# A change to a kernel

A Trainium2 kernel in raw Bass. Each change is traced through the code before it is run; then its result is given, and at the end why.

## The inputs

From the reference program:

~~~python
D_MODEL = 1024
BATCH = 1
SEQ = 128
DEPTH = 1
DEC_BATCH = 1
DEC_SEQ = 1024
PAST_LEN = 256
GRID_W = 64
CONV_W = D_MODEL // 2
DN_HEADS = 4
DK = 128
DV = 128
QK_W = DN_HEADS * DK
V_W = DN_HEADS * DV
D_MIX = CONV_W + V_W
D_FF = ((8 * D_MODEL // 3 + 127) // 128) * 128
CHUNK = 64
EPS = 1e-6
IN_COLS = 3 * CONV_W + 2 * QK_W + 2 * V_W + 4 * DN_HEADS
kernel_name = "hybrid_conv_gdn_diffusion_step"
_drawn_inputs = setup_inputs
def setup_inputs(seed: int = 0) -> dict:
    key = jax.random.key(seed)
    ks = jax.random.split(key, 24)
    nrm = lambda k, shape, s: jax.random.normal(k, shape, jnp.float32) * s
    dt = jnp.exp(jax.random.uniform(ks[10], (DEPTH, 2, DN_HEADS), jnp.float32,
                                    np.log(1e-3), np.log(1e-1)))
    return {
        "x_prompt": nrm(ks[0], (BATCH, SEQ, D_MODEL), 1.0),
        "x_sample": nrm(ks[1], (DEC_BATCH, DEC_SEQ, D_MODEL), 1.0),
        "state_deltanet": nrm(ks[2], (DEC_BATCH, DEPTH, 2, DN_HEADS, DK, DV), 0.3),
        "c": nrm(ks[3], (DEC_BATCH, D_MODEL), 1.0),
        "c_ctx": nrm(ks[4], (D_MODEL,), 1.0),
        "w_ada": nrm(ks[5], (DEPTH, D_MODEL, 6 * D_MODEL), 0.5 * D_MODEL ** -0.5),
        "b_ada": nrm(ks[6], (DEPTH, 6 * D_MODEL), 0.02),
        "norm1_w": 1.0 + nrm(ks[7], (DEPTH, D_MODEL), 0.02),
        "w_in": nrm(ks[8], (DEPTH, D_MODEL, IN_COLS), D_MODEL ** -0.5),
        "conv_a_w": nrm(ks[9], (DEPTH, 3, CONV_W), 0.5),
        "qkv_conv_w": nrm(ks[11], (DEPTH, 3, 2 * QK_W + V_W), 0.5),
        "a_log": jnp.log(jax.random.uniform(ks[12], (DEPTH, 2, DN_HEADS), jnp.float32, 1.0, 16.0)),
        "dt_bias": dt + jnp.log(-jnp.expm1(-dt)),
        "o_norm_w": 1.0 + nrm(ks[13], (DEPTH, DV), 0.02),
        "w_out": nrm(ks[14], (DEPTH, D_MIX, D_MODEL), D_MIX ** -0.5),
        "norm2_w": 1.0 + nrm(ks[15], (DEPTH, D_MODEL), 0.02),
        "w_up": nrm(ks[16], (DEPTH, D_MODEL, 2 * D_FF), D_MODEL ** -0.5),
        "ffn_conv_w": nrm(ks[17], (DEPTH, 3, 3, D_FF), 1.0 / 3.0),
        "w_down": nrm(ks[18], (DEPTH, D_FF, D_MODEL), D_FF ** -0.5),
        "final_norm_w": 1.0 + nrm(ks[19], (D_MODEL,), 0.02),
    }
def setup_inputs(seed=0):
    import zlib
    import numpy as np
    out = dict(_drawn_inputs(seed))
    spreads = {}
    factors = {'state_deltanet': 2.838, 'o_norm_w': 22.394, 'norm2_w': 8.0, 'final_norm_w': 8.153}
    for name, (base, spread) in spreads.items():
        noise = np.random.default_rng([zlib.crc32(name.encode()), seed]).standard_normal(out[name].shape)
        drawn = base * np.exp(spread * noise) if base else spread * noise
        out[name] = __import__('jax').numpy.asarray(drawn.astype(out[name].dtype))
    for name, factor in factors.items():
        out[name] = (out[name] * factor).astype(out[name].dtype)
    return out
~~~

## The kernel

This version passes the check below. Parts that the changes do not touch are left out, as marked.

~~~python
import numpy as np
import concourse.bass as bass
from concourse import mybir
from concourse.alu_op_type import AluOpType as ALU
F32 = mybir.dt.float32
F32R = mybir.dt.float32r
I32 = mybir.dt.int32
ACT = mybir.ActivationFunctionType
P = 128
D = 1024
KT = D // P
LAT, CTX = 1024, 128
T = LAT + CTX
TW = 384
NT = T // TW
GRID = 64
ROWS = LAT // GRID
H = 4
TT_ = T // P
# ... lines 20 to 35 left out
N_QKV, N_AB, N_CONV, N_GATE = 12, 1, 12, 4
N_Z = N_QKV + N_AB + N_CONV + N_GATE
N_OUT = 8
GROUPS = 5
# ... lines 40 to 42 left out
U_OUT = N_Z
U_FFN = U_OUT + N_OUT
U_TAIL = U_FFN + 1 + 12 * GROUPS
N_SPLIT = U_TAIL + 5
B_FFN = U_FFN
B_TAIL = B_FFN + 1 + 16 * GROUPS
# ... lines 49 to 68 left out
class Tally:
    def __init__(self, sem):
        self.sem, self.n, self.i, self.per, self.n0 = sem, 0, None, 0, 0
    def inc(self, ins):
        ins.then_inc(self.sem, 1)
        self.n += 1
        return self.n
    def value(self, n=None):
        n = self.n if n is None else n
        return n if self.i is None else self.i * self.per + n
# ... lines 79 to 84 left out
def build(nc, const, preds, xT, s0, wts, y_out, s_out, yc_d, g_d):
# ... lines 86 to 88 left out
    def place(name, shape, dt, off=None):
        n = 4
        for s in shape[1:]:
            n *= s
        if off is None:
            off = at[0]
            at[0] += (n + 31) // 32 * 32
        return nc.alloc_sbuf_tensor_at(name, shape, dt, offset=off)
# ... lines 97 to 103 left out
    onw = place("onw", [P, 1], F32)
# ... lines 105 to 107 left out
    wH = place("wH", [P, 2, D], F32R)
    wL = place("wL", [P, 2, D], F32R)
    R0 = at[0]
    def blk(n):
        return R0 + n * BLK
    assert blk(35) < 229344
    hH = place("hH", [P, KT, T], F32R, blk(0))
    hL = place("hL", [P, KT, T], F32R, blk(8))
    X = place("X", [P, KT, T], F32, blk(16))
    QKV = place("QKV", [P, 12, T], F32, blk(16))
# ... lines 118 to 123 stand in the diff
    ccb = place("ccb", [P, T], F32, blk(31))
# ... lines 125 to 130 stand in the diff
    def tail_place(name, shape, dt=F32):
        n = 4
        for s in shape[1:]:
            n *= s
        o = off[0]
        off[0] += n
        assert off[0] <= 229344, name
        return place(name, shape, dt, o)
# ... lines 139 to 146 left out
    def dplace(name, shape):
# ... lines 148 to 152 left out
            doff[0] += n
            return place(name, shape, F32, o)
        return tail_place(name, shape)
# ... lines 156 to 173 stand in the diff
    G = place("G", [P, GS + ZC], F32, blk(32))
    fa = place("fa", [P, 2, T], F32, blk(32) + ((GS + ZC) * 4 + 31) // 32 * 32)
# ... lines 176 to 181 stand in the diff
    ps = nc.alloc_psum_tensor("ps", [P, 8, 512], F32)
    def mat(name):
        k = C_MAT + MATS.index(name) * P
        return cst[:, k:k + P]
    def pred(level, upper):
        return prd[:, 2 * level + upper, :]
    def bank3(side, n):
# ... lines 189 to 197 stand in the diff
    side_free = [s["side_free0"], s["side_free1"]]
    dot = [0]
    def plain(eng):
# ... lines 201 to 208 left out
    def units(eng, lo, hi, body):
        n = (hi - lo) // 4
        if n > 1:
            with eng.Fori(0, n) as i:
                for u in range(4):
                    body(i * 4 + (lo + u), lo + u, i)
        else:
            n = 0
        for w in range(lo + 4 * n, hi):
            body(w, w, 0)
    def landed(w4, i):
        return (i + (w4 // RAW + 1)) * 16
    ORDER = {
# ... lines 222 to 228 left out
    STEP, N_STEP = {}, {}
    for e, order in ORDER.items():
        for scan in (False, True):
# ... lines 232 to 234 left out
    SEM = {(e, scan): s[("scan_" if scan else "pre_") + e] for e in ORDER for scan in (False, True)
           if N_STEP[e, scan]}
    with nc.Block() as block:
        @block.sync
        def _(sp):
            sp.dma_start(cst[:], const).then_inc(s["cst_in"], 16)
            def load(w, w4, i):
                sp.dma_start(raw[:, w4 % RAW, :], wts[w]).then_inc(raw_in[w4 % RAW], 16)
            for w in range(RAW):
                load(w, w, 0)
            sp.dma_start(X[:, 0:4, :], xT[:, 0:4, :]).then_inc(s["x_in"], 16)
            def after_ada(w, w4, i):
                sp.wait_ge(s["ada_used"], w - RAW + 1)
                load(w, w4, i)
            def after_split(w, w4, i):
                sp.wait_ge(s["wl_ready"], w - RAW - N_ADA + 1)
                load(w, w4, i)
# ... lines 252 to 281 stand in the diff
                    scan = name.isupper()
                    if scan not in parts:
                        continue
                    t = tile if scan else (tile[0], tile[1] + 1)
                    for d in range(2):
                        def after(e, of, dd, back=0):
# ... lines 288 to 290 left out
                            eng.wait_ge(SEM[e, of.isupper()], t[0] * n + ((t[1] - back) * n + STEP[e, of, dd]))
                        stage(name, d, t, after).then_inc(SEM[me, scan], 1)
# ... lines 293 to 318 left out
        def small(k):
            first = ps[:, k, 0:1]
# ... lines 321 to 348 left out
                    return gp.tensor_tensor(b["QD"][:], b["QE"][:], b["qkv"][:, 0:H, :], ALU.mult)
                after("act", "at", d)
                return gp.tensor_tensor(b["AT"][:], b["AT"][:], bh(mat(("OU", "OL")[d])), ALU.mult)
# ... lines 352 to 357 left out
        def delta_act(act):
# ... lines 359 to 362 left out
            def stage(name, d, t, after):
# ... lines 364 to 375 left out
                if name in ("e1", "e2"):
                    r, scale, f = (b["R1"], -1.0, GE) if name == "e1" else (b["R2"], 1.0, NG)
# ... lines 378 to 423 left out
                    return V.tensor_tensor(b["R1"][:], heads(P0), bh(mat(f"E{d}")), ALU.add)
                if name == "g2":
                    after("dve", "pt", d, 1)
                    return V.tensor_tensor(b["R2"][:], heads(P0), bh(mat(f"I{d}")), ALU.add)
# ... lines 428 to 431 left out
                    return V.tensor_tensor(b["A"][:], heads(P1), b["R1"][:], ALU.mult)
# ... lines 433 to 436 left out
                    return V.tensor_tensor(b["PT"][:], heads(P0), b["R2"][:], ALU.mult)
# ... lines 438 to 440 left out
                    return V.tensor_tensor(b["AT32"][:], heads(P1), bh(mat("D32")), ALU.mult)
# ... lines 442 to 446 left out
                    return V.tensor_tensor(b["T"][:], b["X"][:], bh(cst[:, k:k + Q]), ALU.mult)
                if name == "t1":
                    after("dve", "t0", d)
                    return V.tensor_tensor(b["T"][:], b["T"][:], bh(cst[:, C_SUB:C_SUB + Q]), ALU.add)
# ... lines 451 to 465 left out
                    return V.tensor_tensor(blocks(b["TT"][:]), spread(b["Tt"][:]), mask4("D32"), ALU.mult)
# ... lines 467 to 483 left out
                    return V.tensor_tensor(b["TT"][:], b["TT"][:], heads(P1), ALU.add)
# ... lines 485 to 498 left out
                    return V.tensor_tensor(b["vnew"][r], b["U"][r], heads(S1)[r], ALU.subtract)
# ... lines 500 to 520 left out
        def delta_pe(pe):
            M = nc.tensor.matmul
# ... lines 523 to 618 left out
        def _(pool):
            pool.dma_start(X[:, 4:8, :], xT[:, 4:8, :]).then_inc(s["x_in1"], 16)
            pool.dma_start(prd[:], preds).then_inc(s["prd_in"], 16)
            def low(u, u4):
                pool.wait_ge(s["wh_ready"], u + 1)
                nc.gpsimd.tensor_tensor(wL[:, u4 % 2, :], raw[:, u4 % RAW, :],
                                        wH[:, u4 % 2, :].bitcast(F32), ALU.subtract).then_inc(s["wl_ready"], 1)
            low(0, 0)
            low(1, 1)
            units(pool, 2, U_CONV + 2, lambda u, u4, i: low(u, u4))
            for j in range(4):
# ... lines 630 to 637 stand in the diff
                pool.wait_ge(side_free[w % 2], w // 2 + 1)
# ... lines 639 to 648 stand in the diff
                pool.wait_ge(s["pH_ready"], cnt)
                nc.gpsimd.tensor_tensor(pL[:, slot, :], fa[:, f % 2, :], pH[:, slot, :].bitcast(F32),
                                        ALU.subtract).then_inc(s["pL_ready"], 1)
            low(U_FFN + 2, U_FFN + 2)
# ... lines 653 to 666 left out
        def _(act):
# ... lines 668 to 672 left out
            last.then_inc(s["act_step"], 1)
            def ada_rows(m):
# ... lines 675 to 677 left out
                for j in range(2):
                    last = A(modrow[:, m % 2, 512 * j:512 * j + 512], ps[0:2, 4 + 2 * (m % 2) + j, :], ACT.Copy)
# ... lines 680 to 696 stand in the diff
                act.wait_ge(s["act_step"], astep.value())
                A(rs[:], rs[:], ACT.Exp, scale=-0.5).then_inc(s["rstd_ready"], 1)
            def norm_high(k, ubuf, shift):
                act.wait_ge(s["mod_ready"], 2)
                for b in range(KT):
                    act.wait_ge(s["u_ready"], 8 * k + b + 1)
# ... lines 703 to 711 stand in the diff
            def high(u, u4, i, done=None):
                act.wait_ge(raw_in[u4 % RAW], landed(u4 + N_ADA, i))
                A(wH[:, u4 % 2, :], raw[:, u4 % RAW, :], ACT.Copy).then_inc(s["wh_ready"], 1)
            high(0, 0, 0)
# ... lines 716 to 741 left out
            def norm_qk(n):
                act.wait_ge(s["qkv_done"], N_QKV)
                if n:
                    act.wait_ge(s["qm_done"], n)
                A(qn[:], QKV[:, n, :], ACT.Square).then_inc(s["qs_ready"], 1)
                for j in range(NT):
                    act.wait_ge(s["qs_done"], NT * n + (j + 1 if j < 1 else NT))
                    A(qn[:, j * TW:j * TW + TW], ps[:, 6 + (NT * n + j) % 2, 0:TW], ACT.Ln,
                      bias=biases[:, 0:1]).then_inc(s["qs_read"], 1)
                act.wait_ge(s["qs_read"], NT * n + NT)
                A(qn[:], qn[:], ACT.Exp, scale=-0.5, bias=(biases[:, 1:2] if n < H else 0.0)).then_inc(s["qr_ready"], 1)
            b = N_QKV
            act.wait_ge(s["blk_done"], b + 1)
# ... lines 755 to 757 left out
            last.then_inc(side_free[b % 2], 1)
            for j in range(4):
                for k in range(3):
                    b = U_CONV + 3 * j + k
                    act.wait_ge(s["blk_done"], b + 1)
# ... lines 763 to 780 stand in the diff
                    last = A(tb[:, n * TW:n * TW + TW], bank3(b % 2, n), ACT.Tanh, scale=0.5)
                last.then_inc(s["tanh_done"], 1)
            act.wait_ge(s["abt_ready"], 1)
            act.wait_ge(s["tanh_done"], N_QKV + N_GATE)
            act.wait_ge(side_free[(N_Z - 1) % 2], (N_Z - 1) // 2 + 1)
            ab = ps[:, 6, 0:TT_ * 16].rearrange("p (t c) -> p t c", c=16)
            A(gA[:], ab[:, :, 0:8], ACT.Exp, scale=-1.0).then_inc(s["g_act"], 1)
            act.wait_ge(s["g_dve"], 2)
            A(gL[:], gA[:], ACT.Ln)
            A(gC[:], gC[:], ACT.Exp, scale=-1.0).then_inc(s["g_act"], 1)
            act.wait_ge(s["g_act"], 2)
            A(gC[:], gC[:], ACT.Ln, bias=biases[:, 2:3])
            A(cst[:, C_ALOG:C_ALOG + 8], cst[:, C_ALOG:C_ALOG + 8], ACT.Exp).then_inc(s["g_act"], 1)
            act.wait_ge(s["g_pe"], 1)
# ... lines 795 to 799 left out
            act.wait_ge(s["g_dve"], 5)
            A(field(GG), gp(0), ACT.Copy)
            A(field(NG), gp(0), ACT.Copy, scale=-1.0)
            A(v4(gB), gp(0), ACT.Exp)
            A(field(KE), gp(1), ACT.Exp)
# ... lines 805 to 832 stand in the diff
            act.wait_ge(s["ffn_init"], 1)
            def gt_block(f, side):
                if not isinstance(f, int) or f:
                    act.wait_ge(s["fc_done"], f)
                evac_rows(side, gs, gc, 1).then_inc(side_free[side], 1)
            def gelu(f, f4):
                act.wait_ge(s["fc_done"], f + 1)
                A(fa[:, f4 % 2, :], fa[:, f4 % 2, :], ACT.Gelu_apprx_tanh).then_inc(s["gelu_done"], 1)
            def p_high(f, f4, slot, side, nfree):
                act.wait_ge(side_free[side], nfree)
                A(pH[:, slot, :], fa[:, f4 % 2, :], ACT.Copy).then_inc(s["pH_ready"], 1)
# ... lines 844 to 846 left out
            with act.Fori(0, GROUPS) as g:
# ... lines 848 to 856 left out
                for j in range(4):
                    act.wait_ge(s["blk_done"], g * 16 + (b0 + 8 + 2 * j + 2))
                    high(g * 12 + (ub0 + 8 + j + 2), ub0 + 8 + j + 2, g * 3)
            f0 = 4 * GROUPS
            act.wait_ge(s["blk_done"], B_TAIL + 1)
# ... lines 862 to 864 left out
            act.wait_ge(s["blk_done"], B_TAIL + 2)
            high(U_TAIL + 3, U_TAIL + 3, 0)
            p_high(f0, f0, 0, (B_TAIL + 1) % 2, (B_TAIL + 1) // 2 + 1)
            gelu(f0 + 1, f0 + 1)
# ... lines 869 to 875 stand in the diff
            V.memset(biases[:, 0:1], EPS)
            V.memset(biases[:, 1:2], -0.5 * float(np.log(P)))
# ... lines 878 to 880 left out
            V.tensor_scalar(onw[:], cst[:, C_ON:C_ON + 1], 0.5, None, ALU.mult).then_inc(s["oz"], 1)
            dve.wait_ge(s["act_step"], 1)
# ... lines 883 to 899 left out
            def norm_apply(k, scl, ubuf, rs, shift):
                dve.wait_ge(s["rstd_ready"], k + 1)
                def u_of(b):
# ... lines 903 to 907 left out
                    last.then_inc(s["u_ready"], 1)
                u_of(0)
                for b in range(KT):
                    if b + 1 < KT:
                        u_of(b + 1)
                    dve.wait_ge(s["hH_ready"], 8 * k + b + 1)
                    dve.wait_ge(s["u_ready"], 8 * k + b + 1)
                    for which, (lo, hi) in enumerate(((0, LAT), (LAT, T))):
                        last = V.scalar_tensor_tensor(hL[:, b, lo:hi], ubuf[:, b % 2, lo:hi],
# ... lines 917 to 922 stand in the diff
            norm_apply(0, sc1, ub, rstd, 0)
            add_bias(2, 6, 3)
            scale_of(sc2, 4, C_N2)
            dve.wait_ge(s["hL_ready"], 8)
# ... lines 927 to 929 left out
            step = Tally(s["dve_step"])
# ... lines 931 to 942 left out
            def qkv_block(b, b4, chain):
# ... lines 944 to 951 left out
                src = (lambda t: t[:]) if isinstance(b, int) else (lambda t: t[:].unsqueeze(1))
                V.scalar_tensor_tensor(dst, src(tb), 1.0, src(acc), ALU.add, ALU.mult).then_inc(s["qkv_done"], 1)
# ... lines 954 to 961 left out
            def norm_qk(b):
                n = b - B_NORM - 1
                if 0 <= n < 2 * H:
                    dve.wait_ge(s["qr_ready"], n + 1)
                    V.tensor_tensor(QKV[:, n, :], QKV[:, n, :], qn[:], ALU.mult).then_inc(s["qm_done"], 1)
            for j in range(4):
# ... lines 968 to 973 left out
                dve.wait_ge(s["conv_done"], N_QKV + j)
                per = TW // GRID
                for n in range(NT):
                    rows = min(per, ROWS - n * per)
                    V.tensor_tensor(zs[:, n * per:n * per + rows, 1:GRID + 1],
                                    bank3(b % 2, n)[:, 0:rows * GRID].rearrange("p (r c) -> p r c", c=GRID),
                                    ccb[:, n * TW:n * TW + rows * GRID].rearrange("p (r c) -> p r c", c=GRID), ALU.mult)
                V.tensor_tensor(zc[:, 1:CTX + 1], bank3(b % 2, NT - 1)[:, TW - CTX:TW], ccb[:, LAT:T],
                                ALU.mult).then_inc(side_free[b % 2], 1)
                dve.wait_ge(side_free[b % 2], b // 2 + 1)
# ... lines 984 to 991 stand in the diff
                for n in range(NT):
                    last = V.tensor_tensor(ccb[:, n * TW:n * TW + TW], bank3(b % 2, n), acc[:, n * TW:n * TW + TW],
                                           ALU.mult)
                last.then_inc(side_free[b % 2], 1)
                norm_qk(b)
            for g in range(N_GATE):
                b = U_GATE + g
                dve.wait_ge(s["tanh_done"], N_QKV + g + 1)
                if g:
                    dve.wait_ge(s["gate_out"], 16 * g)
# ... lines 1002 to 1010 left out
            V.tensor_tensor(gB[:], ab[:, :, 8:16], b8(C_DTB), ALU.add).then_inc(s["g_dve"], 1)
            dve.wait_ge(s["g_dve"], 1)
            V.scalar_tensor_tensor(gC[:], gB[:], -1.0, gB[:], ALU.mult, ALU.max)
            V.tensor_scalar(gA[:], gA[:], 1.0, None, ALU.add).then_inc(s["g_dve"], 1)
# ... lines 1015 to 1017 left out
            V.scalar_tensor_tensor(la[:], gB[:], 0.0, gC[:], ALU.max, ALU.add).then_inc(s["g_dve"], 1)
            dve.wait_ge(s["g_dve"], 3)
            V.scalar_tensor_tensor(la[:], la[:], -1.0, b8(C_ALOG), ALU.mult, ALU.mult).then_inc(s["g_dve"], 1)
            dve.wait_ge(s["g_dve"], 4)
# ... lines 1022 to 1024 left out
            V.tensor_copy(field(BT), v4(gA)).then_inc(s["g_dve"], 1)
            dve.wait_ge(s["g_act"], 4)
            V.tensor_tensor(field(BG), v4(gA), v4(gB), ALU.mult)
            V.tensor_tensor(field(GE), field(GG), v4(gL), ALU.subtract).then_inc(s["sc_tab"], 1)
            dve.wait_ge(s["gate_out"], 16 * N_GATE)
            V.memset(oT[:], 0.0).then_inc(s["oz"], 1)
# ... lines 1031 to 1044 stand in the diff
                for n in range(NT):
                    lo, hi = n * TW, min((n + 1) * TW, LAT)
                    last = V.scalar_tensor_tensor(xs(lo, hi), bank3(side, n)[:, 0:hi - lo], mod[:, gate * 8 + ob, 0:1],
# ... lines 1048 to 1050 left out
                last.then_inc(side_free[side], 1)
            dve.wait_ge(s["x2_in"], 16)
            for ob in range(KT):
# ... lines 1054 to 1059 stand in the diff
            V.memset(G[:], 0.0).then_inc(s["ffn_init"], 1)
            gs = G[:, 0:GS].rearrange("p (r c) -> p r c", c=GRID + 2)
            gc = G[:, GS:GS + ZC]
            fch = Tally(s["dve_step"])
            fch.n = step.n
            def conv9(f, f4, side, nfree):
                dve.wait_ge(side_free[side], nfree)
# ... lines 1067 to 1070 left out
                first = True
                for dy in range(3):
                    for dx in range(3):
                        src = gs[:, dy:dy + ROWS, dx:dx + GRID]
                        if first:
                            V.tensor_scalar(dst, src, w(3 * dy + dx), None, ALU.mult) if dy != 1 else None
                            last = V.tensor_scalar(dctx, gc[:, 0:CTX], w(3), None, ALU.mult)
                            first = False
# ... lines 1079 to 1115 left out
            dve.wait_ge(s["pL_ready"], f0)
            conv9(f0 + 1, f0 + 1, B_TAIL % 2, B_TAIL // 2 + 1)
            product(f0, f0, (B_TAIL + 1) % 2, B_TAIL + 2)
            product(f0 + 1, f0 + 1, (B_TAIL + 2) % 2, B_TAIL + 3)
            for ob in range(KT):
# ... lines 1121 to 1126 stand in the diff
                if b >= 2:
                    dve.wait_ge(s[f"y_out{b % 2}"], 16 * (b // 2))
                V.scalar_tensor_tensor(yb[:, b % 2, :], X[:, b, :], cst[:, C_NF + b:C_NF + b + 1], rstd3[:],
                                       ALU.mult, ALU.mult).then_inc(s["y_ready"], 1)
        @block.tensor
        def _(pe):
            M = nc.tensor.matmul
# ... lines 1134 to 1141 left out
            def turn(m):
                pe.wait_ge(s["modrow_ready"], m + 1)
                for b in range(KT):
# ... lines 1145 to 1198 stand in the diff
                if n or j == 2 or not isinstance(base, int):
                    pe.wait_ge(s["qs_read"], base * NT + (m - 1))
                M(ps[:, 6 + m % 2, 0:TW], mat("ones"), qn[:, j * TW:j * TW + TW], start=True,
                  stop=True).then_inc(s["qs_done"], 1)
# ... lines 1203 to 1207 left out
            units(pe, B_NORM + 1 + 2 * H, N_Z, lambda u, u4, i: model_block(u, u4, (u4 % 2, i * 2 + u4 // 2), no_wait))
# ... lines 1209 to 1212 left out
            last.then_inc(s["abt_ready"], 1)
            pe.wait_ge(s["g_dve"], 4)
# ... lines 1215 to 1218 left out
            for k in range(2):
                last = M(ps[:, 7, 144 + 72 * k:216 + 72 * k], mat(f"CB{k}"), la[:].rearrange("p t c -> p (t c)"),
                         start=True, stop=True)
# ... lines 1222 to 1263 stand in the diff
    from concourse.bass_utils import run_bass_kernel_spmd
    f = lambda a: np.asarray(a, dtype=np.float32)
    cols = lambda a: f(a).reshape(-1, P).T
# ... lines 1267 to 1273 left out
    xT = np.ascontiguousarray(tok.T.reshape(KT, P, T).transpose(1, 0, 2))
# ... lines 1275 to 1281 left out
    blk = lambda lo: unit(wi[:, lo:lo + P])
# ... lines 1283 to 1304 left out
    ins = {"const": const, "preds": preds.reshape(P, -1, Q), "xT": xT, "s0": s0, "wts": wts}
    dts = {"preds": I32}
# ... lines 1307 to 1313 stand in the diff
    yt = r["y"].transpose(1, 0, 2).reshape(D, T).T
    return (np.ascontiguousarray(yt[LAT:])[None], np.ascontiguousarray(yt[:LAT])[None],
            np.ascontiguousarray(r["st"].transpose(1, 2, 0, 3))[None, None])
~~~

## The check

Each version is built for the chip and then run in the instruction-level simulator with its race detector on. The run must end, and the outputs must be finite and agree with the reference within bounds. A version can fail by a data race, a semaphore race, a deadlock, NaN or inf, wrong values, a read of memory that it has not written, or a refusal by the build. The simulator fills memory that was never written with NaN and refuses most reads of bytes that still belong to an earlier tile.

## Change 1, to the kernel above

~~~diff
--- before.py
+++ after.py
@@ -118,6 +118,7 @@
     sq = place("sq", [P, 2, T], F32, blk(28))
     rstd = place("rstd", [P, T], F32, blk(30))
     ub = place("ub", [P, 2, T], F32, blk(31))
+    ss = place("ss", [P, T], F32, blk(34))
     ZS, ZC = ROWS * (GRID + 2), CTX + 2
     zp = place("zp", [P, ZS + ZC], F32, blk(28))
     acc = place("acc", [P, T], F32, blk(30))
@@ -125,6 +126,8 @@
     tb = place("tb", [P, T], F32, blk(32))
     abT = place("abT", [2 * 2 * H, T], F32, blk(33))
     modrow = place("modrow", [2, 2, D], F32, blk(33))
+    ycH = place("ycH", [P, T], F32R, blk(32))
+    ycL = place("ycL", [P, T], F32R, blk(31))
     qn = place("qn", [P, T], F32, blk(34))
     oT = place("oT", [P, H, T], F32, blk(28))
     off = [blk(32)]
@@ -156,18 +159,19 @@
     for d in range(2):
         b = {}
         b["qkv"] = dplace(f"dqkv{d}", [P, 12, P])
-        for nm in ("R1", "R2", "A", "AT", "AT32", "TT", "kbg", "ke", "QD", "PT", "U", "W", "vnew", "Sa", "Sb"):
+        for nm in ("R1", "R2", "A", "AT", "AT32", "TT", "kbg", "ke", "QD", "PT", "U", "W", "vnew"):
             b[nm] = dplace(f"{nm}{d}", [P, H, P])
+        for nm in ("Sa", "Sb"):
+            b[nm] = tail_place(f"{nm}{d}", [P, H, P])
         b["QE"], b["Xf"], b["vb"] = b["kbg"], b["A"], b["R1"]
         for nm in ("T", "Tt", "X"):
             b[nm] = dplace(f"{nm}{d}", [P, H, Q])
         b["sc"] = dplace(f"sc_{d}", [P, 32])
         b["cd"] = dplace(f"cd{d}", [P, 8])
         dl.append(b)
-    osq = place("osq", [P, 2, T], F32, blk(24))
-    ors = place("ors", [P, T], F32, blk(26))
-    ogt = place("ogt", [P, 2, T], F32, blk(32))
-    om = place("om", [P, T], F32, blk(27))
+    osq = place("osq", [P, H, T], F32, blk(4))
+    ors = place("ors", [P, H, T], F32, blk(12))
+    og = place("og", [P, H, T], F32, blk(24))
     pH = place("pH", [P, 4, T], F32R, blk(24))
     pL = place("pL", [P, 4, T], F32R, blk(28))
     GS = (ROWS + 2) * (GRID + 2)
@@ -176,6 +180,8 @@
     sq2 = place("sq2", [P, 2, T], F32, blk(24))
     rstd2 = place("rstd2", [P, T], F32, blk(26))
     ub2 = place("ub2", [P, 2, T], F32, blk(27))
+    ss2 = place("ss2", [P, T], F32, blk(29))
+    ss3 = place("ss3", [P, T], F32, blk(5))
     sq3 = place("sq3", [P, 2, T], F32, blk(0))
     rstd3 = place("rstd3", [P, T], F32, blk(2))
     yb = place("yb", [P, 2, T], F32, blk(3))
@@ -189,9 +195,9 @@
         return ps[:, 3 * side + n, 0:TW]
     names = ("cst_in prd_in x_in x_in1 s0_in0 s0_in1 st_out0 st_out1 bias_set z_init ffn_init oz "
              "wh_ready wl_ready ada_used modrow_ready modps_ready mod_ready qs_ready qs_done qs_read qr_ready qm_done sc_ready sq_ready "
-             "sq_used rstd_ready u_ready hH_ready hL_ready blk_done side_free0 side_free1 conv_step "
-             "conv_done tanh_done qkv_done yc_out gate_out abt_ready g_act g_dve g_pe sc_tab pre_pe pre_act pre_dve "
-             "pre_pool scan_pe scan_dve scan_pool x2_in yc_in0 yc_in1 gt_in0 gt_in1 o_sq o_st o_rs o_m mixH mixL fc_done gelu_done "
+             "sq_used st_done rstd_ready u_ready hH_ready hL_ready blk_done side_free0 side_free1 conv_step "
+             "conv_done tanh_done qkv_done yc_out0 yc_out1 yc_high yc_low gate_out abt_ready g_act g_dve g_pe sc_tab pre_pe pre_act pre_dve "
+             "pre_pool scan_pe scan_dve scan_pool x2_in yH_in0 yH_in1 yL_in0 yL_in1 gt_in o_sq o_st o_ln o_rs o_m mixH mixL fc_done gelu_done "
              "pH_ready pL_ready y_ready y_out0 y_out1 dve_step act_step").split()
     s = {n: nc.alloc_semaphore(n) for n in names}
     raw_in = [nc.alloc_semaphore(f"raw_in{k}") for k in range(RAW)]
@@ -252,30 +258,24 @@
             units(sp, RAW, N_ADA + RAW, after_ada)
             ahead = N_ADA + U_OUT + 2 + RAW
             units(sp, N_ADA + RAW, ahead, after_split)
+            for d in range(2):
+                sp.wait_ge(SEM["act", False], (TT_ - 1) * N_STEP["act", False] + STEP["act", "cp", d])
+            sp.dma_start(og[:], g_d).then_inc(s["gt_in"], 16)
+            sp.dma_start(X[:], xT).then_inc(s["x2_in"], 16)
             for (e, scan), sem in SEM.items():
                 sp.wait_ge(sem, TT_ * N_STEP[e, scan])
+            for j in range(2):
+                sp.dma_start(hH[:, 2 * j:2 * j + 2, :], yc_d[:, 2 * j:2 * j + 2, :]).then_inc(s[f"yH_in{j}"], 16)
+                sp.dma_start(hL[:, 2 * j:2 * j + 2, :], yc_d[:, 4 + 2 * j:6 + 2 * j, :]).then_inc(s[f"yL_in{j}"], 16)
             for d in range(2):
                 sp.dma_start(s_out[:, d, :, :], dl[d]["Sa"][:]).then_inc(s[f"st_out{d}"], 16)
-            for j in range(2):
-                sp.dma_start(ogt[:, j, :], yc_d[:, j, :]).then_inc(s[f"yc_in{j}"], 16)
-            for d in range(2):
-                sp.wait_ge(s[f"st_out{d}"], 16)
-            sp.dma_start(X[:], xT).then_inc(s["x2_in"], 16)
-            for j in range(2, 4):
-                sp.wait_ge(s["mixL"], j - 1)
-                sp.dma_start(ogt[:, j % 2, :], yc_d[:, j, :]).then_inc(s[f"yc_in{j % 2}"], 16)
-            for h in range(H):
-                if h < 2:
-                    sp.wait_ge(s["mixL"], h + 3)
-                else:
-                    sp.wait_ge(s["o_m"], h - 1)
-                sp.dma_start(ogt[:, h % 2, :], g_d[:, h, :]).then_inc(s[f"gt_in{h % 2}"], 16)
             units(sp, ahead, N_UNITS, after_split)
             for b in range(KT):
                 sp.wait_ge(s["y_ready"], b + 1)
                 sp.dma_start(y_out[:, b, :], yb[:, b % 2, :]).then_inc(s[f"y_out{b % 2}"], 16)
             for k in range(2):
                 sp.wait_ge(s[f"y_out{k}"], 16 * KT // 2)
+                sp.wait_ge(s[f"st_out{k}"], 16)
         def delta_run(eng, me, stage, between=None):
             def run(tile, parts):
                 for name in ORDER[me]:
@@ -630,8 +630,11 @@
                 for k in range(3):
                     w = U_CONV + 3 * j + k
                     low(w + 2, w + 2)
-                pool.wait_ge(side_free[w % 2], w // 2 + 1)
-                pool.dma_start(yc_d[:, j, :], ccb[:]).then_inc(s["yc_out"], 16)
+                pool.wait_ge(s["yc_high"], j + 1)
+                nc.gpsimd.tensor_tensor(ycL[:], ccb[:], ycH[:].bitcast(F32), ALU.subtract).then_inc(s["yc_low"], 1)
+                pool.dma_start(yc_d[:, j, :], ycH[:]).then_inc(s["yc_out0"], 16)
+                pool.wait_ge(s["yc_low"], j + 1)
+                pool.dma_start(yc_d[:, 4 + j, :], ycL[:]).then_inc(s["yc_out1"], 16)
             for g in range(N_GATE):
                 w = U_GATE + g
                 low(w + 2, w + 2)
@@ -639,10 +642,9 @@
                 pool.dma_start(g_d[:, g, :], acc[:]).then_inc(s["gate_out"], 16)
             pool.wait_ge(s["gate_out"], 16 * N_GATE)
             delta_pool(pool)
-            for k in range(KT):
-                pool.wait_ge(s["mixH"], k + 1)
-                src = ogt[:, k % 2, :] if k < 4 else om[:]
-                nc.gpsimd.tensor_tensor(hL[:, k, :], src, hH[:, k, :].bitcast(F32),
+            for h in range(H):
+                pool.wait_ge(s["mixH"], h + 1)
+                nc.gpsimd.tensor_tensor(hL[:, 4 + h, :], oT[:, h, :], hH[:, 4 + h, :].bitcast(F32),
                                         ALU.subtract).then_inc(s["mixL"], 1)
             units(pool, U_OUT + 2, U_FFN + 2, lambda u, u4, i: low(u, u4))
             def p_low(f, slot, cnt):
@@ -680,17 +682,17 @@
                 last.then_inc(s["modrow_ready"], 1)
             astep = Tally(s["act_step"])
             astep.n = 1
-            def norm_stats(k, sqb, rs, side):
-                for b in range(KT):
-                    if k == 0:
-                        act.wait_ge(s["x_in"] if b < 4 else s["x_in1"], 16)
-                    else:
-                        xb = (U_OUT, B_TAIL + 3)[k - 1] + b
-                        act.wait_ge(side_free[xb % 2], xb // 2 + 1)
-                    if b >= 2:
-                        act.wait_ge(s["sq_used"], 8 * k + b - 1)
-                    A(sqb[:, b % 2, :], X[:, b, :], ACT.Square).then_inc(s["sq_ready"], 1)
-                act.wait_ge(s["sq_used"], 8 * k + KT)
+            def square(k, b, sqb, total):
+                if k == 0:
+                    act.wait_ge(s["x_in"] if b < 4 else s["x_in1"], 16)
+                else:
+                    xb = (U_OUT, B_TAIL + 3)[k - 1] + b
+                    act.wait_ge(side_free[xb % 2], xb // 2 + 1)
+                if b >= 3:
+                    act.wait_ge(s["sq_used"], 7 * k + b - 2)
+                A(sqb[:, b % 2, :] if b else total[:], X[:, b, :], ACT.Square).then_inc(s["sq_ready"], 1)
+            def norm_rstd(k, rs, side):
+                act.wait_ge(s["st_done"], k + 1)
                 for n in range(NT):
                     last = A(rs[:, n * TW:n * TW + TW], bank3(side, n), ACT.Ln, scale=1.0 / D, bias=biases[:, 0:1])
                 astep.inc(last)
@@ -703,9 +705,11 @@
                     A(hH[:, b, 0:LAT], ubuf[:, b % 2, 0:LAT], ACT.Identity, bias=mod[:, shift * 8 + b, 0:1])
                     A(hH[:, b, LAT:T], ubuf[:, b % 2, LAT:T], ACT.Identity,
                       bias=mod[:, shift * 8 + b, 1:2]).then_inc(s["hH_ready"], 1)
+            for b in range(KT):
+                square(0, b, sq, ss)
             ada_rows(0)
             ada_rows(1)
-            norm_stats(0, sq, rstd, 0)
+            norm_rstd(0, rstd, 0)
             norm_high(0, ub, 0)
             for m in range(2, 6):
                 ada_rows(m)
@@ -763,18 +767,24 @@
                     high(b + 2, b + 2, 0)
                     if k == 0:
                         if j:
-                            act.wait_ge(s["yc_out"], 16 * j)
+                            act.wait_ge(s["yc_out1"], 16 * j)
                         for n in range(NT):
                             last = A(ccb[:, n * TW:n * TW + TW], bank3(b % 2, n), ACT.Copy)
                         last.then_inc(side_free[b % 2], 1)
+                    if k == 2:
+                        act.wait_ge(side_free[b % 2], b // 2 + 1)
+                        act.wait_ge(s["qkv_done"], N_QKV)
+                        if j:
+                            act.wait_ge(s["yc_out0"], 16 * j)
+                        A(ycH[:], ccb[:], ACT.Copy).then_inc(s["yc_high"], 1)
                     if 0 <= b - B_NORM < 2 * H:
                         norm_qk(b - B_NORM)
             for g in range(N_GATE):
                 b = U_GATE + g
                 act.wait_ge(s["blk_done"], b + 1)
                 high(b + 2, b + 2, 0)
-                act.wait_ge(side_free[(b - 2) % 2], (b - 2) // 2 + 1)
-                act.wait_ge(s["qkv_done"], N_QKV)
+                if g == 0:
+                    act.wait_ge(s["yc_out0"], 16 * 4)
                 if g:
                     act.wait_ge(side_free[(b - 1) % 2], (b - 1) // 2 + 1)
                 for n in range(NT):
@@ -805,28 +815,26 @@
             A(field(CD0), gp(2), ACT.Exp)
             A(field(CD1), gp(3), ACT.Exp).then_inc(s["g_act"], 1)
             delta_act(act)
-            for j in range(4):
-                act.wait_ge(s[f"yc_in{j % 2}"], 16 * (j // 2 + 1))
-                A(hH[:, j, :], ogt[:, j % 2, :], ACT.Copy).then_inc(s["mixH"], 1)
             act.wait_ge(SEM["dve", True], TT_ * N_STEP["dve", True])
             for h in range(H):
-                A(osq[:, h % 2, :], oT[:, h, :], ACT.Square).then_inc(s["o_sq"], 1)
+                A(osq[:, h, :], oT[:, h, :], ACT.Square).then_inc(s["o_sq"], 1)
+            for h in range(H):
                 act.wait_ge(s["o_st"], h + 1)
-                if h:
-                    act.wait_ge(s["dve_step"], h)
                 for n in range(NT):
-                    last = A(ors[:, n * TW:n * TW + TW], bank3((h + 1) % 2, n), ACT.Ln, scale=1.0 / P,
+                    last = A(ors[:, h, n * TW:n * TW + TW], bank3(h % 2, n), ACT.Ln, scale=1.0 / P,
                              bias=biases[:, 0:1])
-                astep.inc(last)
-                act.wait_ge(s["act_step"], astep.value())
-                A(ors[:], ors[:], ACT.Exp, scale=-0.5).then_inc(s["o_rs"], 1)
+                last.then_inc(s["o_ln"], 1)
+            for h in range(H):
+                act.wait_ge(s["o_ln"], h + 1)
+                A(ors[:, h, :], ors[:, h, :], ACT.Exp, scale=-0.5).then_inc(s["o_rs"], 1)
+            for h in range(H):
                 act.wait_ge(s["o_m"], h + 1)
-                A(hH[:, 4 + h, :], om[:], ACT.Copy).then_inc(s["mixH"], 1)
-            def out_unit(b, b4, i):
+                A(hH[:, 4 + h, :], oT[:, h, :], ACT.Copy).then_inc(s["mixH"], 1)
+            for b in range(U_OUT, U_FFN):
                 act.wait_ge(s["blk_done"], b + 1)
-                high(b + 2, b4 + 2, i)
-            units(act, U_OUT, U_FFN, lambda u, u4, i: out_unit(u, u4, i))
-            norm_stats(1, sq2, rstd2, 1)
+                high(b + 2, b + 2, 0)
+                square(1, b - U_OUT, sq2, ss2)
+            norm_rstd(1, rstd2, 1)
             norm_high(1, ub2, 3)
             gs = G[:, 0:GS].rearrange("p (r c) -> p r c", c=GRID + 2)
             gc = G[:, GS:GS + ZC]
@@ -869,7 +877,9 @@
             act.wait_ge(s["blk_done"], B_TAIL + 3)
             high(U_TAIL + 4, U_TAIL + 4, 0)
             p_high(f0 + 1, f0 + 1, 1, (B_TAIL + 2) % 2, (B_TAIL + 2) // 2 + 1)
-            norm_stats(2, sq3, rstd3, 1)
+            for b in range(KT):
+                square(2, b, sq3, ss3)
+            norm_rstd(2, rstd3, 1)
         @block.vector
         def _(dve):
             V = nc.vector
@@ -917,6 +927,13 @@
                                                       mod[:, shift * 8 + b, which:which + 1],
                                                       hH[:, b, lo:hi].bitcast(F32), ALU.add, ALU.subtract)
                     last.then_inc(s["hL_ready"], 1)
+            def add_square(k, b, sqb, total):
+                dve.wait_ge(s["sq_ready"], 8 * k + b + 1)
+                if b > 1:
+                    dve.wait_ge(s["sq_used"], 7 * k + b - 1)
+                V.tensor_tensor(total[:], total[:], sqb[:, b % 2, :], ALU.add).then_inc(s["sq_used"], 1)
+            for b in range(1, KT):
+                add_square(0, b, sq, ss)
             add_bias(0, 2, 1)
             scale_of(sc1, 1, C_N1)
             dve.wait_ge(s["mod_ready"], 2)
@@ -984,8 +1001,8 @@
                 dve.wait_ge(s["qkv_done"], N_QKV)
                 if j:
                     dve.wait_ge(side_free[(b - 2) % 2], (b - 2) // 2 + 1)
+                norm_qk(b)
                 conv3(chain, lambda t: cst[:, C_CA + 4 * t + j:C_CA + 4 * t + j + 1], s["conv_done"])
-                norm_qk(b)
                 b += 1
                 dve.wait_ge(s["blk_done"], b + 1)
                 dve.wait_ge(s["conv_done"], N_QKV + j + 1)
@@ -1031,14 +1048,12 @@
             dve.wait_ge(s["oz"], 2)
             delta_dve(dve)
             dve.wait_ge(SEM["dve", True], TT_ * N_STEP["dve", True])
+            dve.wait_ge(s["gt_in"], 16)
             for h in range(H):
                 dve.wait_ge(s["o_rs"], h + 1)
-                if h:
-                    dve.wait_ge(s["mixL"], 4 + h)
-                step.inc(V.tensor_tensor(om[:], oT[:, h, :], ors[:], ALU.mult))
+                step.inc(V.tensor_tensor(oT[:, h, :], oT[:, h, :], ors[:, h, :], ALU.mult))
                 dve.wait_ge(s["dve_step"], step.value())
-                dve.wait_ge(s[f"gt_in{h % 2}"], 16 * (h // 2 + 1))
-                V.scalar_tensor_tensor(om[:], om[:], onw[:, 0:1], ogt[:, h % 2, :], ALU.mult,
+                V.scalar_tensor_tensor(oT[:, h, :], oT[:, h, :], onw[:, 0:1], og[:, h, :], ALU.mult,
                                        ALU.mult).then_inc(s["o_m"], 1)
             def residual(b, side, ob, gate):
                 xs = (lambda lo, hi: X[:, ob, lo:hi])
@@ -1054,6 +1069,9 @@
                 b = U_OUT + ob
                 dve.wait_ge(s["blk_done"], b + 1)
                 residual(b, b % 2, ob, 2)
+                if ob > 1:
+                    add_square(1, ob - 1, sq2, ss2)
+            add_square(1, KT - 1, sq2, ss2)
             dve.wait_ge(side_free[(U_FFN - 1) % 2], (U_FFN - 1) // 2 + 1)
             norm_apply(1, sc2, ub2, rstd2, 3)
             dve.wait_ge(s["hL_ready"], 16)
@@ -1121,6 +1139,9 @@
                 b = B_TAIL + 3 + ob
                 dve.wait_ge(s["blk_done"], b + 1)
                 residual(b, b % 2, ob, 5)
+                if ob > 1:
+                    add_square(2, ob - 1, sq3, ss3)
+            add_square(2, KT - 1, sq3, ss3)
             dve.wait_ge(side_free[(B_TAIL + 10) % 2], (B_TAIL + 10) // 2 + 1)
             dve.wait_ge(s["rstd_ready"], 3)
             for b in range(KT):
@@ -1145,54 +1166,70 @@
                     last = M(ps[:, 3, 16 * m + 2 * b:16 * m + 2 * b + 2], modrow[:, m % 2, P * b:P * b + P],
                              mat("ident")[0:2, 0:2], start=True, stop=True)
                 last.then_inc(s["modps_ready"], 1)
-            def stats(k, sqb, side):
-                for b in range(KT):
-                    pe.wait_ge(s["sq_ready"], 8 * k + b + 1)
-                    for n in range(NT):
-                        last = M(bank3(side, n), mat("ones"), sqb[:, b % 2, n * TW:n * TW + TW],
-                                 start=(b == 0), stop=(b == KT - 1))
-                    last.then_inc(s["sq_used"], 1)
+            def stats(k, total, side):
+                pe.wait_ge(s["sq_used"], 7 * k + 7)
+                for n in range(NT):
+                    last = M(bank3(side, n), mat("ones"), total[:, n * TW:n * TW + TW], start=True, stop=True)
+                last.then_inc(s["st_done"], 1)
             pe.wait_ge(s["sc_ready"], 2)
             ada(0)
             ada(1)
             turn(0)
             turn(1)
-            stats(0, sq, 0)
+            stats(0, ss, 0)
             for m in range(2, 6):
                 ada(m)
                 if m >= 3:
                     turn(m - 1)
             turn(5)
             pe.wait_ge(s["mod_ready"], 3)
-            def product_block(slot, side, kts, left, right, ready):
+            def product_step(side, k, kts, left, right):
+                rh, rl = right(k)
+                for w, lo in ((wH, False), (wL, True)):
+                    lhs = left(w, k)
+                    for n in range(NT):
+                        c = slice(n * TW, n * TW + TW)
+                        last = M(bank3(side, n), lhs, rh[:, c], start=(k == 0 and not lo),
+                                 stop=(lo and k == kts - 1))
+                        if not lo:
+                            M(bank3(side, n), lhs, rl[:, c], start=False, stop=False)
+                return last
+            def product_block(side, kts, left, right, ready):
                 for k in range(kts):
                     ready(k)
-                    rh, rl = right(k)
-                    for w, lo in ((wH, False), (wL, True)):
-                        lhs = left(w, k)
-                        for n in range(NT):
-                            c = slice(n * TW, n * TW + TW)
-                            last = M(bank3(side, n), lhs, rh[:, c], start=(k == 0 and not lo),
-                                     stop=(lo and k == kts - 1))
-                            if not lo:
-                                M(bank3(side, n), lhs, rl[:, c], start=False, stop=False)
+                    last = product_step(side, k, kts, left, right)
                 last.then_inc(s["blk_done"], 1)
+            def h_of(k):
+                return hH[:, k, :], hL[:, k, :]
+            def w_of(u4):
+                return lambda w, k: w[:, u4 % 2, k * P:k * P + P]
             def model_block(u, u4, free, ready):
                 pe.wait_ge(s["wl_ready"], u + 1)
                 if free[1] is not None:
                     pe.wait_ge(side_free[free[0]], free[1])
-                product_block(u4 % 2, free[0], KT, lambda w, k: w[:, u4 % 2, k * P:k * P + P],
-                              lambda k: (hH[:, k, :], hL[:, k, :]), ready)
+                product_block(free[0], KT, w_of(u4), h_of, ready)
+            def model_pair(u, b, ready):
+                for k in range(KT):
+                    ready(k)
+                    for o in range(2):
+                        if k == 0:
+                            pe.wait_ge(s["wl_ready"], u + o + 1)
+                            if b + o >= 2:
+                                pe.wait_ge(side_free[(b + o) % 2], (b + o) // 2)
+                        last = product_step((b + o) % 2, k, KT, w_of(u + o), h_of)
+                        if k == KT - 1:
+                            last.then_inc(s["blk_done"], 1)
             no_wait = lambda k: None
             h1_ready = lambda k: pe.wait_ge(s["hL_ready"], k + 1)
-            for u in range(4):
-                model_block(u, u, (u % 2, u // 2 or None), h1_ready)
+            model_pair(0, 0, h1_ready)
+            for u in (2, 3):
+                model_block(u, u, (u % 2, u // 2), no_wait)
             units(pe, 4, B_NORM, lambda u, u4, i: model_block(u, u4, (u4 % 2, i * 2 + u4 // 2), no_wait))
             model_block(B_NORM, B_NORM, (B_NORM % 2, B_NORM // 2), no_wait)
             def norm_qk(k, n, base):
-                if k not in (2, 4, 6):
+                if k not in (4, 5, 6):
                     return
-                j = k // 2 - 1
+                j = k - 4
                 m = NT * n + j
                 if j == 0:
                     pe.wait_ge(s["qs_ready"], base + (n + 1))
@@ -1222,42 +1259,58 @@
             last.then_inc(s["g_pe"], 1)
             delta_pe(pe)
             for h in range(H):
-                side = (h + 1) % 2
                 pe.wait_ge(s["o_sq"], h + 1)
                 if h >= 2:
-                    pe.wait_ge(s["o_rs"], h - 1)
+                    pe.wait_ge(s["o_ln"], h - 1)
                 for n in range(NT):
-                    last = M(bank3(side, n), mat("ones"), osq[:, h % 2, n * TW:n * TW + TW], start=True, stop=True)
+                    last = M(bank3(h % 2, n), mat("ones"), osq[:, h, n * TW:n * TW + TW], start=True, stop=True)
                 last.then_inc(s["o_st"], 1)
-            pe.wait_ge(s["o_rs"], 3)
-            units(pe, U_OUT, U_FFN, lambda u, u4, i: model_block(
-                u, u4, (u4 % 2, i * 2 + u4 // 2),
-                lambda k: pe.wait_ge(s["mixL"], k + 1)))
+            pe.wait_ge(s["o_ln"], H)
+            def mix_ready(k):
+                if k < 4:
+                    pe.wait_ge(s[f"yH_in{k // 2}"], 16)
+                    pe.wait_ge(s[f"yL_in{k // 2}"], 16)
+                else:
+                    pe.wait_ge(s["mixL"], k - 3)
+            model_pair(U_OUT, U_OUT, mix_ready)
+            for u in range(U_OUT + 2, U_FFN):
+                model_block(u, u, (u % 2, u // 2), no_wait)
             pe.wait_ge(side_free[1], (B_FFN - 2) // 2 + 1)
-            stats(1, sq2, 1)
+            stats(1, ss2, 1)
             pe.wait_ge(s["rstd_ready"], 2)
-            model_block(U_FFN, U_FFN, (B_FFN % 2, B_FFN // 2), lambda k: pe.wait_ge(s["hL_ready"], 9 + k))
-            def down(u, u4, b, bdyn, fis, width, p0):
+            model_pair(U_FFN, B_FFN, lambda k: pe.wait_ge(s["hL_ready"], 9 + k))
+            def p_of(k):
+                return pH[:, k, :], pL[:, k, :]
+            def down(u, u4, b, bdyn, fis, width, p0, first):
+                left = lambda o: lambda w, k: w[:, u4 % 2, (k * width + o) * P:(k * width + o) * P + P]
                 pe.wait_ge(s["wl_ready"], u + 1)
-                for o in range(width):
+                if first:
+                    pe.wait_ge(s["pL_ready"], p0 + (fis - 1))
+                    for o in range(2):
+                        pe.wait_ge(side_free[(b + o) % 2], bdyn + (b + o) // 2)
+                        for k in range(fis - 1):
+                            product_step((b + o) % 2, k, fis, left(o), p_of)
+                    pe.wait_ge(s["pL_ready"], p0 + fis)
+                    for o in range(2):
+                        product_step((b + o) % 2, fis - 1, fis, left(o), p_of).then_inc(s["blk_done"], 1)
+                for o in range(2 if first else 0, width):
                     pe.wait_ge(side_free[(b + o) % 2], bdyn + (b + o) // 2)
-                    product_block(u4 % 2, (b + o) % 2, fis,
-                                  lambda w, k: w[:, u4 % 2, (k * width + o) * P:(k * width + o) * P + P],
-                                  lambda k: (pH[:, k, :], pL[:, k, :]),
-                                  lambda k: pe.wait_ge(s["pL_ready"], p0 + (k + 1)))
+                    product_block((b + o) % 2, fis, left(o), p_of, no_wait)
             with pe.Fori(0, GROUPS) as g:
-                for k in range(8):
+                for k in range(1, 8):
                     u, b = U_FFN + 1 + k, B_FFN + 1 + k
                     model_block(g * 12 + u, u, (b % 2, g * 8 + b // 2), no_wait)
                 for j in range(4):
                     u, b = U_FFN + 9 + j, B_FFN + 9 + 2 * j
-                    down(g * 12 + u, u, b, g * 8, 4, 2, g * 4)
-            for k in range(3):
+                    down(g * 12 + u, u, b, g * 8, 4, 2, g * 4, j == 0)
+                u, b = U_FFN + 13, B_FFN + 17
+                model_block(g * 12 + u, u, (b % 2, g * 8 + b // 2), no_wait)
+            for k in range(1, 3):
                 model_block(U_TAIL + k, U_TAIL + k, ((B_TAIL + k) % 2, (B_TAIL + k) // 2), no_wait)
             for j in range(2):
-                down(U_TAIL + 3 + j, U_TAIL + 3 + j, B_TAIL + 3 + 4 * j, 0, 2, 4, 4 * GROUPS)
+                down(U_TAIL + 3 + j, U_TAIL + 3 + j, B_TAIL + 3 + 4 * j, 0, 2, 4, 4 * GROUPS, j == 0)
             pe.wait_ge(side_free[1], (B_TAIL + 9) // 2 + 1)
-            stats(2, sq3, 1)
+            stats(2, ss3, 1)
 def kernel(x_prompt, x_sample, state_deltanet, c, c_ctx, w_ada, b_ada, norm1_w, w_in, conv_a_w, qkv_conv_w,
            a_log, dt_bias, o_norm_w, w_out, norm2_w, w_up, ffn_conv_w, w_down, final_norm_w):
     import concourse.bacc as bacc
@@ -1307,7 +1360,7 @@
     args = [nc.dram_tensor(k, v.shape, dts.get(k, F32), kind="ExternalInput").ap() for k, v in ins.items()]
     y = nc.dram_tensor("y", (P, KT, T), F32, kind="ExternalOutput").ap()
     st = nc.dram_tensor("st", (P, 2, H, P), F32, kind="ExternalOutput").ap()
-    yc = nc.dram_tensor("yc", (P, 4, T), F32, kind="Internal").ap()
+    yc = nc.dram_tensor("yc", (P, 8, T), F32R, kind="Internal").ap()
     gd = nc.dram_tensor("gd", (P, 4, T), F32, kind="Internal").ap()
     build(nc, *args, y, st, yc, gd)
     r = run_bass_kernel_spmd(nc, [ins], core_ids=[0]).results[0]
~~~

### Trace

**1. The hunks, in order.**
- 118: `ss` at blk(34).
- 125: `ycH` at blk(32), `ycL` at blk(31).
- 156: `Sa`/`Sb` go to `tail_place`. `osq` is at blk(4), `ors` at blk(12), `og` at blk(24). `ogt` and `om` leave.
- 176: `ss2` at blk(29), `ss3` at blk(5).
- 189: semaphores `st_done`, `yc_out0/1`, `yc_high/low`, `yH_in*`, `yL_in*`, `gt_in`, `o_ln`.
- 252 (sync): `og` and `X` load early, yc loads straight into hH/hL, and the st_out waits move to the end.
- 630, 639 (pool): ycL subtraction and two stores per j; mixL covers four heads.
- 680, 703 (act): `square` and `norm_rstd` replace `norm_stats`. All eight squares precede `ada_rows(0)`.
- 763: ycH is written at k == 2, and the gate waits change.
- 805, 869: per-head norm, squares inside the output loop, squares at the tail.
- 917, 984, 1031, 1054, 1121 (dve): `add_square`, `norm_qk` moved, oT updated in place.
- 1145, 1222 (pe): `stats` reads one total; `product_step`, `model_pair` and `down` are reordered.
- 1307: yc has 8 slots in F32R.

**2. Where does `ss` lie?** `hH` takes 8 tiles of T*4 = 4608 bytes between blk(0) and blk(8), so a block spans at least 4608 bytes. `assert blk(35) < 229344` bounds a block below 229344/35 = 6552 bytes. `ss` begins one block after blk(33). At blk(33) stands `modrow = place("modrow", [2, 2, D], F32, blk(33))`, with 2*1024*4 = 8192 bytes per partition on partitions 0 and 1. The size 8192 exceeds any block size that the assertion permits. With 4608-byte blocks, modrow covers the first 3584 bytes of blk(34), which are columns 0..895 of `ss` on partitions 0 and 1. Slot 0 (bytes 0..4095) stays clear. Slot 1 (bytes 4096..8191) reaches in: its j = 0 half covers 4096..6143 and crosses byte 4608, and its j = 1 half lies wholly inside `ss`.

**3. Who touches those bytes, and when?** ACT runs `square(0, 0..7)`. With b = 0 it writes `total[:]`, which is `ss`. DVE runs `add_square(0, b)` for b = 1..7, each reading and writing `ss`. ACT then runs `ada_rows(0)` and `ada_rows(1)`; the latter writes `modrow[:, 1, ...]`. PE runs `ada(0)`, `ada(1)`, `turn(0)`, `turn(1)`, then `stats(0, ss, 0)`, which waits for `sq_used >= 7`.

**4. Does anything order DVE's additions before ACT's slot-1 write?** ACT's last square, b = 7, waits for `sq_used >= 7*0 + 7 - 2 = 5`. That covers the additions of b = 1..5. The b = 6 addition needs sq_ready 7, and the b = 7 addition needs sq_ready 8, which ACT raises itself just before moving to `ada_rows`. Neither addition has a printed edge to the modrow write. PE's `ada(1)` precedes its `sq_used` wait, so it carries no edge from these additions either. The waits at the head of `ada_rows` (675-677) are left out; the printed PE order offers them only the ada products. In the other direction, DVE's b = 7 addition waits only for sq_ready 8 and sq_used 6, not for modrow. The two accesses are unordered.

**5. Would a lucky order give correct data?** `turn(1)` waits for `modrow_ready >= 2` and comes before `stats(0, ...)`. Slot 1 is therefore always written before PE reads `ss`. Partitions 0 and 1 of the total then hold adaLN rows, or those rows plus late squares, or `turn(1)` reads rows with squares added. The norm of columns 0..895 would be wrong on every schedule. The unordered pair of step 4 also exists on every schedule, so the detector has it before any comparison of outputs.

**6. Do ycH and ycL conflict?** `ycL` at blk(31) is the same space as `ccb`. Pool subtracts in place after `yc_high`, which follows ACT's read. The next ccb write waits for `yc_out1 >= 16*j`, and that store follows `yc_low`. For j >= 1 this chain also orders the next ycH write after Pool's previous read.

**7. What about the first gate?** `tb` is blk(32), the same bytes as ycH. At g == 0 ACT waits only for `yc_out0 >= 64`. The ycH store is issued behind Pool's subtraction, but its completion does not prove that the subtraction finished reading ycH; `yc_low` is waited for only afterwards. `blk_done` of the first gate needs wl_ready of U_CONV+12, and those `low` calls precede the j = 3 subtraction. No printed wait orders this subtraction before the tanh write into tb. This is a second possible race, later than the first.

**8. Is the mix region sound?** yc goes into hH tiles 0..3 and hL tiles 0..3, while osq holds blk 4..7 and ors blk 12..15. `hH[4+h]` overwrites osq[h] after `o_m`, which lies behind o_rs and all four o_ln waits, hence behind PE's reads. `hL[4+h]` overwrites ors[h] after `mixH`, behind DVE's use of it. That chain holds.

**9. Are ss2 and ss3 sound?** ss2 at blk(29) overlays oT[1], whose last Pool reader precedes mixL and so `blk_done`; sq2, rstd2 and ub2 end at 29. ss3 at blk(5) follows yb at 3..4, and the last model block there is finished before the tail residuals. At k = 1, b = 3 waits for sq_used 7 + 1 = 8, the addition of b = 1, which frees slot 1. Both hold.

**10. Sa after the moved st_out wait.** Sa now lies in the tail region, which starts at blk(32), as G does. The offsets depend on left-out lines, so whether the G or fa writes can reach Sa during its store stays undecided.

**11. PE order.** `model_pair(0, 0, ...)` uses units 0 and 1 in wH slots 0 and 1 and bank sides 0 and 1. Each side has its own start at k = 0 in separate banks. In `down`, `first` in the group loop (fis = 4) waits for p0+3, computes k = 0..2 for both outputs, then waits for p0+4. Unit U_FFN+1 is taken by the pair and the group loop shifts by one, so the counts agree at 7+8+1 = 16 blocks per group.

**12. Weighing.** The `ss`/`modrow` overlap is fixed by printed sizes and by the block bound, and the accesses of DVE and ACT to it have no printed ordering. The race detector should report it near the start of the run. On a chip the same overlap would give wrong values. The tb/ycH pair is a later possible race of the same kind. The forecast is a data race.

Verdict before the run: it fails with a data race (chance of passing: 3 in 100).

### Result

The version was refused by the build.

~~~text
ValueError: only gpsimd can initiate dmas that cast (dtypes that differ, or float32r to float32r), but attempted to cast in_=AP(tensor=DRamTensorHandle(name='yc', shape=VecI64([128, 8, 1152]), dtype=dt.float32r, base_partition=0, manual_sbuf_range=None, manual_base_name=None, donated_from=None), offset=0, ap=[[9216, 128], [1152, 2], [1, 1152]], const_val=None, runtime_checks=(), dep_tracking_offset=None) to out=AP(tensor=SBTensorHandle(name='hH_62', shape=VecI64([128, 8, 1152]), dtype=dt.float32r, base_partition=0, manual_sbuf_range=(61248, 98112), manual_base_name='hH', donated_from=None), offset=0, ap=[[9216, 128], [1152, 2], [1, 1152]], const_val=None, runtime_checks=(), dep_tracking_offset=None)
  line 1365, in kernel: build(nc, *args, y, st, yc, gd)
  line 244, in build: @block.sync
  line 268, in _: sp.dma_start(hH[:, 2 * j:2 * j + 2, :], yc_d[:, 2 * j:2 * j + 2, :]).then_inc(s[f"yH_in{j}"], 16)
~~~

## Trying a fix

The message says that only gpsimd may start a DMA from float32r to float32r. Change 1 made `yc` F32R and let `sp` copy `yc_d` into `hH`, line 268; `in_` and `out` are both float32r. The next line does the same with `hL`, so all four loads are at fault. The Trainium skill's page "DMA: Bandwidth & Descriptors" says that a float32r destination always casts, and ties casts to GpSimd. The repair moves the four loads to `pool`, which already issues the stores, behind the waits on every `SEM` and behind `yc_out1` at 64, since no printed wait counts the fourth `ycL` store. A bitcast would keep `sp`. Also mended are steps 2 to 5, confirmed by `hH` at (61248, 98112), 4608 bytes a block, and step 7.

~~~diff
--- before.py
+++ after.py
@@ -119,5 +119,5 @@
     rstd = place("rstd", [P, T], F32, blk(30))
     ub = place("ub", [P, 2, T], F32, blk(31))
-    ss = place("ss", [P, T], F32, blk(34))
+    ss = place("ss", [P, T], F32, blk(24))
     ZS, ZC = ROWS * (GRID + 2), CTX + 2
     zp = place("zp", [P, ZS + ZC], F32, blk(28))
@@ -265,7 +265,4 @@
             for (e, scan), sem in SEM.items():
                 sp.wait_ge(sem, TT_ * N_STEP[e, scan])
-            for j in range(2):
-                sp.dma_start(hH[:, 2 * j:2 * j + 2, :], yc_d[:, 2 * j:2 * j + 2, :]).then_inc(s[f"yH_in{j}"], 16)
-                sp.dma_start(hL[:, 2 * j:2 * j + 2, :], yc_d[:, 4 + 2 * j:6 + 2 * j, :]).then_inc(s[f"yL_in{j}"], 16)
             for d in range(2):
                 sp.dma_start(s_out[:, d, :, :], dl[d]["Sa"][:]).then_inc(s[f"st_out{d}"], 16)
@@ -643,4 +640,10 @@
             pool.wait_ge(s["gate_out"], 16 * N_GATE)
             delta_pool(pool)
+            for (e, scan), sem in SEM.items():
+                pool.wait_ge(sem, TT_ * N_STEP[e, scan])
+            pool.wait_ge(s["yc_out1"], 16 * 4)
+            for j in range(2):
+                pool.dma_start(hH[:, 2 * j:2 * j + 2, :], yc_d[:, 2 * j:2 * j + 2, :]).then_inc(s[f"yH_in{j}"], 16)
+                pool.dma_start(hL[:, 2 * j:2 * j + 2, :], yc_d[:, 4 + 2 * j:6 + 2 * j, :]).then_inc(s[f"yL_in{j}"], 16)
             for h in range(H):
                 pool.wait_ge(s["mixH"], h + 1)
@@ -786,4 +789,5 @@
                 if g == 0:
                     act.wait_ge(s["yc_out0"], 16 * 4)
+                    act.wait_ge(s["yc_low"], 4)
                 if g:
                     act.wait_ge(side_free[(b - 1) % 2], (b - 1) // 2 + 1)
~~~

The four casting loads now start from gpsimd, behind the waits that `sp` used, and each semaphore keeps its count of 16. `ss` at blk(24) lies past `X`, and `QKV` takes those bytes only after `rstd_ready`. The added waits count work that needs nothing later, so no deadlock is expected. The open risk is a second hidden race: `Sa` read by its store while `G` or `fa` is written, or left-out loads into the moved `Sa` and `Sb`. Chance of passing: 60 in 100.

The patched version passed the check.

The run confirms that the gpsimd loads build and that the check finds no fault in the patched version; change 1 with only its loads moved was not run, and nothing was run on a chip. The range (61248, 98112) in the message gives only the size of `hH`, 36864 bytes, which is 8 tiles of 4608; it shows neither the spacing of the blocks nor the orderings of steps 3 to 5, so it does not confirm those steps. The patch cures the fault. It gives up issuing these loads from `sp`: they now stand in Pool's program before the `mixL` subtractions. The moved `ss`, the `yc_low` wait and the `yc_out1` wait were not tested alone, and neither was the claim about a bitcast.

## Why change 1 failed

Only gpsimd may start a DMA that casts, and a float32r destination makes a cast even from a float32r source. The rule is in the build's message and in the Trainium skill's DMA page. Before the change `yc` was F32 and `sp` loaded it into the F32 tile `ogt`; ACT's Copy then wrote `hH`, so no DMA of `yc` had a float32r side.

On a chip. The build refuses this version, so no program exists and nothing reaches a chip.

The trace in hindsight. No step tested the DMA's dtypes against its issuing engine. Step 1 held both halves, "yc loads straight into hH/hL" under sync and "yc has 8 slots in F32R", and never joined them. Step 8 checked the destination tiles for overlap and order, and did not ask which engine may issue a load into them.

Step 12 ranked a race first, though a build refusal precedes anything the simulator can report. The arithmetic behind the race stands on recount: `modrow` needs 8192 bytes, a block spans at least 4608 and less than 6552, and ACT's last square waits for `sq_used` 5. No run shows either race, because the refused version never ran. The patched version has neither: `ss` moves to `blk(24)`, and the first gate gains `act.wait_ge(s["yc_low"], 4)`, which closes step 7's pair. Step 10 left the store of `Sa` undecided; the check reported no race there in the patched version.

To carry over. When a change gives a DRAM buffer or a DMA destination the dtype float32r, check the engine that issues each DMA: a float32r destination counts as a cast even from a float32r source, and only gpsimd may issue it.
